# A change to a kernel

A Trainium2 kernel in raw Bass. Each change is traced through the code before it is run; then its result is given, and at the end why.

## The inputs

From the reference program:

~~~python
D_MODEL = 1024
BATCH = 1
SEQ = 512
DEPTH = 2
N_MIXERS = 2
N_LAYERS_A = (DEPTH + N_MIXERS - 1) // N_MIXERS
N_LAYERS_B = DEPTH // N_MIXERS
LRU_WIDTH = D_MODEL
LRU_HEADS = 4
LRU_HEAD_DIM = LRU_WIDTH // LRU_HEADS
CONV_WIDTH = 4
LRU_C = 8.0
MIN_RAD = 0.9
MAX_RAD = 0.999
POOL_WINDOWS = (2, 4, 8, 16)
POOL_GROUPS = len(POOL_WINDOWS)
POOL_GROUP_DIM = D_MODEL // POOL_GROUPS
D_FF = 4 * D_MODEL
N_MOD = 6
EPS = 1e-6
GRID_W = 64
HEAD_DIM = 64
NA_HEADS = 6
NA_WIN_H = 8
NA_WIN_W = 16
A_WIDTH = NA_HEADS * HEAD_DIM
MLA_HEADS = 6
MLA_Q_RANK = 256
MLA_KV_RANK = 128
MLA_NOPE = 64
MLA_ROPE = 32
MLA_QK = MLA_NOPE + MLA_ROPE
MLA_V = 64
B_WIDTH = MLA_HEADS * MLA_V
ROPE_THETA = 10000.0
Q_BLOCK = 128
CONV_GROUPS = 4
CONV_CH = CONV_GROUPS * HEAD_DIM
CONV_W = 3
C_WIDTH = CONV_CH
D_MIX = A_WIDTH + B_WIDTH + C_WIDTH
IN_SIZES = (A_WIDTH, A_WIDTH, A_WIDTH, MLA_Q_RANK, MLA_KV_RANK, MLA_ROPE, C_WIDTH, C_WIDTH, C_WIDTH)
IN_COLS = sum(IN_SIZES)
N_EXPERTS = 16
def setup_inputs(seed=0):
    out = dict(first_inputs(seed))
    for name, value in second_inputs(seed + 1).items():
        if name != "x":
            out[name + "_2"] = value
    return out
def setup_inputs(seed=0):
    import zlib
    import numpy as np
    out = dict(_drawn_inputs(seed))
    spreads = {}
    factors = {'lru_b_y': 3.88,
     'lru_b_in': 2.736,
     'lru_conv_b': 2.758,
     'lru_b_a': 8.0,
     'lru_b_x': 8.0,
     'lru_b_out': 3.597,
     'q_norm_a_2': 4.64,
     'k_norm_a_2': 5.401,
     'cq_norm_2': 4.184,
     'q_norm_b_2': 4.882,
     'k_norm_b_2': 4.885,
     'b_router_2': 5.633}
    for name, (base, spread) in spreads.items():
        noise = np.random.default_rng([zlib.crc32(name.encode()), seed]).standard_normal(out[name].shape)
        drawn = base * np.exp(spread * noise) if base else spread * noise
        out[name] = jnp.asarray(drawn.astype(out[name].dtype))
    for name, factor in factors.items():
        out[name] = (out[name] * factor).astype(out[name].dtype)
    return out
~~~

## The kernel

This version passes the check below. Parts that the changes do not touch are left out, as marked.

~~~python
from contextlib import ExitStack
import concourse.bass as bass
from concourse import mybir
F32 = mybir.dt.float32
U32 = mybir.dt.uint32
ACT = mybir.ActivationFunctionType
ALU = mybir.AluOpType
AX = mybir.AxisListType
P = 128
D = 1024
S = 512
KC = D // P
TC = S // P
FF = 4096
FC = FF // P
DEPTH = 2
EPS = 1e-6
WINDOWS = (2, 4, 8, 16)
PAD = 16
GRID = 64
NA_HEADS, HD = 6, 64
A_W = NA_HEADS * HD
RPB_H, RPB_W = 15, 31
TOEP = 2 * GRID - 1
B_HEADS, QK, NOPE, ROPE, VD = 6, 96, 64, 32, 64
QR, KVR = 256, 128
CONV = 256
EXPERTS, CAP, EFF = 16, 64, 1024
SLOT = 4096
GELU_C = 0.7978845608028654
VROWS = 35
DVE_LAYER = 173
ROW_A = dict(norm_mix_g=0, norm_ffn_g=16, lru_b_y=32, lru_b_in=40, lru_conv_w=48, lru_conv_b=80,
             lru_b_a=88, lru_b_x=96, lru_lambda=104, lru_b_out=112, pool_scale=120)
B_MOD, B_FINAL, B_C, B_ROWS = 0, 96, 104, 112
G_MIX, G_FFN, G_OUT, G_CQ, G_CKV, G_CONV, G_QA, G_KA = 0, 8, 16, 24, 26, 27, 33, 34
C_ID, C_FLIP, C_MASK, C_COS, C_SIN, C_INV, C_N = 0, 128, 256, 320, 384, 448, 512
class Chain:
    def __init__(self, eng, sem):
        self.eng, self.sem, self.n, self.loops = eng, sem, 0, []
    def value(self):
        v = self.n
        for reg, per in self.loops:
            v = reg * per + v
        return v
    def __call__(self, ins):
        self.n += 1
        ins.then_inc(self.sem, 1)
        self.eng.wait_ge(self.sem, self.value())
    def enter(self, reg, per):
        self.loops.append((reg, per))
        return self.n
    def leave(self, n0, count):
        reg, per = self.loops.pop()
        assert self.n - n0 == per, (self.n - n0, per)
        self.n = n0 + per * count
class Settle:
    def __init__(self, eng, sem):
        self.eng, self.sem = eng, sem
    def __call__(self):
        self.eng.sem_inc(self.sem, 1)
    def wait_ge(self, sem, value):
        self.eng.wait_ge(sem, value)
        if not isinstance(value, int):
            self()
def R1_IN(s, f):
    if s:
        return 16 * (f + 1)
    return 16 * (f + 1) + (112 if f >= 2 else 0) + (48 if f >= 7 else 0)
def one(ap):
    return ap.rearrange("p a n -> p (a n)")
def program(nc, a, out):
    with ExitStack() as ctx:
        def sb(name, shape, dt=F32):
            return ctx.enter_context(nc.sbuf_tensor(name, shape, dt))
        def sem(name):
            return ctx.enter_context(nc.semaphore(name))
        arena = sb("arena", [P, 50176])
        def at(lo, n, pat=None, **kw):
            v = arena[:, lo:lo + n]
            return v.rearrange(pat, **kw) if pat else v
        ps = ctx.enter_context(nc.psum_tensor("ps", [P, 8, 512], F32))
# ... lines 83 to 85 left out
        vrow = sb("vrow", [P, 3, P])
        vA = sb("vA", [P, P])
        vB = sb("vB", [P, B_ROWS])
        v2 = sb("v2", [P, DEPTH * VROWS])
        modc = sb("modc", [P, 96])
        small = sb("small", [P, 16, 8])
        qkg = sb("qkg", [P, 2, DEPTH, QK])
        wr = sb("wr", [P, DEPTH, KC, EXPERTS])
# ... lines 94 to 115 left out
        R = 32768
# ... lines 117 to 123 left out
        W = R + 11776
# ... lines 125 to 163 left out
        toep = nc.dram_tensor("toep", (DEPTH, NA_HEADS * RPB_H * TOEP), F32, kind="Internal").ap()
        xn_dram = nc.dram_tensor("xn_rows", (S, D), F32, kind="Internal").ap()
# ... lines 166 to 168 left out
        names = """const_in vecB_in vecA_in vec2_in x_in toep_zero rpb_in toep_out
          vec_T vec_cols xr_T x_done cond_t cond mod_sum mod_ps mod_cols
          sq_done ss_done inv_done rstd_done hn_part h_done
          lam lru_const
# ... lines 173 to 183 left out
        sm = {n: sem(n) for n in names}
# ... lines 185 to 192 left out
        F_FFN = ([3, 3, 3, 2], [8, 7, 7, 6])
        O_FFN = (0, 1)
        R1_FILLS = (12, 11, 11, 10)
        USES = [9, 9, 17, 17, 18, 18]
# ... lines 197 to 205 left out
            def fill(s, dst, src):
                if fills[s] >= 1:
                    sp.wait_ge(r1_used[s], fills[s])
                fills[s] += 1
                sp.dma_start(dst, src).then_inc(r1_in[s], 16)
            def k_rows(w, c0, c1, k0=0, k1=KC):
                return w.rearrange("(k p) n -> p k n", p=P)[:, k0:k1, c0:c1]
            def slot(s, k):
                return ring1[s].rearrange("p (k n) -> p k n", k=k)
# ... lines 215 to 233 left out
            def ffn(l):
                f0, o = F_FFN[l], O_FFN[l]
                settle()
                with sp.Fori(0, 2) as i:
                    for b in range(4):
                        s = (o + b) % 4
                        sp.wait_ge(r1_used[s], i + f0[s])
                        sp.dma_start(slot(s, KC), a["ffn_w1"][l].rearrange("(k p) n -> p k n", p=P)
                                     [:, :, bass.ds(i * 2048 + 512 * b, 512)]).then_inc(r1_in[s], 16)
                settle()
                with sp.Fori(0, 2) as i:
                    for b in range(4):
                        s = (o + b) % 4
                        sp.wait_ge(r1_used[s], i + (f0[s] + 2))
                        sp.dma_start(slot(s, FC), a["ffn_w2"][l].rearrange("(k p) n -> p k n", p=P)
                                     [:, :, bass.ds(i * 512 + P * b, P)]).then_inc(r1_in[s], 16)
# ... lines 250 to 275 left out
                def bias_tiles(h, i):
                    src = toep[bass.ds(l, 1), bass.ds(h * (RPB_H * TOEP), RPB_H * TOEP)]
                    for q in range(2):
                        view = bass.AP(src.tensor, src.offset + (1 - q) * TOEP, [[1, GRID], [1, 13 * TOEP + GRID]])
                        sp.dma_start(bias[i][q * GRID:(q + 1) * GRID].rearrange("p r n -> p (r n)")
                                     [:, 0:13 * TOEP + GRID], view).then_inc(bias_in[i], 16)
# ... lines 282 to 312 left out
                def half(e):
                    return e // 2 if isinstance(e, int) else pair_i
# ... lines 315 to 323 left out
        def _(act):
            settle = Settle(act, sm["settled"])
            def A(out, in_, *args, **kw):
                if settling:
                    settle()
                return nc.scalar.activation(out, in_, *args, **kw)
# ... lines 330 to 344 left out
            def second_vectors(l):
                o = l * VROWS
                for n, r, k in (("norm_mix_2", G_MIX, 8), ("norm_ffn_2", G_FFN, 8), ("out_norm_2", G_OUT, 8),
                                ("cq_norm_2", G_CQ, 2), ("ckv_norm_2", G_CKV, 1)):
                    act.dma_start(vrow[o + r:o + r + k, 2, :],
                                  a[n][l].rearrange("(r p) -> r p", p=P)).then_inc(sm["vec2_in"], 16)
                act.dma_start(vrow[o + G_CONV:o + G_CONV + 6, 2, :],
                              a["conv_w_2"][l].rearrange("w (r p) -> (w r) p", p=P)).then_inc(sm["vec2_in"], 16)
                for n, r in (("q_norm_a_2", G_QA), ("k_norm_a_2", G_KA)):
                    for i in range(2):
                        act.dma_start(vrow[o + r:o + r + 1, 2, HD * i:HD * i + HD],
                                      a[n][l:l + 1, :]).then_inc(sm["vec2_in"], 16)
            act.wait_ge(sm["vec_cols"], 1)
            A(small[:, 0, :], vB[:, B_C:B_C + 8], ACT.Tanh, scale=0.5).then_inc(sm["cond_t"], 1)
            for k in range(KC):
                act.wait_ge(sm["xr_T"], k + 1)
                A(xT[:, k, :], ps[:, k % 4, :], ACT.Copy).then_inc(sm["x_done"], 1)
            act.wait_ge(sm["vec_T"], 2)
            A(vA[:, :], ps[:, 4, 0:P], ACT.Copy).then_inc(sm["vec_cols"], 1)
            act.wait_ge(sm["vec_cols"], 2)
            A(small[:, 1, :], vA[:, 104:112], ACT.Abs).then_inc(sm["lam"], 1)
            act.wait_ge(sm["lam"], 1)
            A(small[:, 2, :], small[:, 1, :], ACT.Exp, scale=-1.0).then_inc(sm["lam"], 1)
            A(small[:, 3, :], vA[:, 88:96], ACT.Copy, scale=0.5).then_inc(sm["lru_const"], 1)
            A(small[:, 4, :], vA[:, 96:104], ACT.Copy, scale=0.5).then_inc(sm["lru_const"], 1)
            def second_tables():
                for l in range(DEPTH):
# ... lines 372 to 383 left out
            def norm(u):
                for k in range(KC):
                    act.wait_ge(sm["x_done"], 8 * u + k + 1)
                    A(squares[u][:, k, :], xT[:, k, :], ACT.Square).then_inc(sm["sq_done"], 1)
                act.wait_ge(sm["inv_done"], u + 1)
                A(tmp[1], tmp[0], ACT.Sqrt).then_inc(sm["rstd_done"], 1)
                if u == 4:
                    return
                l, g, sh = u // 2, 5 + u, (0, 3)[u % 2]
                for k in range(KC):
                    act.wait_ge(sm["hn_part"], 8 * u + k + 1)
                    dst = hp[:, k, PAD:] if u == 2 else hT[:, k, :]
                    A(dst, hT[:, k, :], ACT.Identity, scale=small[:, g, k:k + 1],
                      bias=modc[:, l * 48 + sh * 8 + k:l * 48 + sh * 8 + k + 1]).then_inc(sm["h_done"], 1)
            norm(0)
            second_tables()
            settling.append(1)
            with act.Fori(0, 2) as i:
                for b in range(4):
                    c, t = i * 4 + b, tmp[2 + b % 2]
                    act.wait_ge(sm["y_ps"], c + 1)
                    A(one(gelu_b[:, bass.ds(c, 1), :]), ps[:, b, :], ACT.Identity,
                      bias=vA[:, bass.ds(c + 32, 1)]).then_inc(sm["y_sb"], 1)
                    act.wait_ge(sm["y_sb"], c + 1)
                    A(t, one(gelu_b[:, bass.ds(c, 1), :]), ACT.Square).then_inc(sm["y_sq"], 1)
# ... lines 409 to 412 left out
            def x_in(c, b):
                act.wait_ge(sm["xi_ps"], c + 1)
                A(one(xr[:, bass.ds(c, 1), 3:515]), ps[:, b, :], ACT.Identity,
                  bias=vA[:, bass.ds(c + 40, 1)]).then_inc(sm["xi_sb"], 1)
            def gates(c, j):
                t, n0 = tmp[2 + j], c * 3
                act.wait_ge(sm["gate_ps"], c + 1)
                A(t, ps[:, 2 + 2 * j, :], ACT.Tanh, scale=0.5, bias=small[:, 3, bass.ds(c, 1)]).then_inc(sm["gate_act"], 1)
                act.wait_ge(sm["gate_act"], n0 + 1)
                A(one(xr[:, bass.ds(c, 1), 0:512]), t, ACT.Tanh, scale=small[:, 10, bass.ds(c, 1)],
                  bias=small[:, 10, bass.ds(c, 1)]).then_inc(sm["gate_act"], 1)
                act.wait_ge(sm["gate_free"], c + 1)
                A(tmp[4 + j], ps[:, 3 + 2 * j, :], ACT.Tanh, scale=0.5, bias=small[:, 4, bass.ds(c, 1)]).then_inc(sm["gate_act"], 1)
            act.wait_ge(sm["lru_const"], 3)
            for j in range(2):
# ... lines 428 to 442 left out
            def ffn(l):
                with act.Fori(0, 2) as i:
                    for b, j in ((b, j) for b in range(4) for j in range(4)):
                        c = i * 16 + (4 * b + j)
                        act.wait_ge(sm["f1_ps"], c + (l * 32 + 1))
                        if j == 3:
                            act.sem_inc(r1_used[(O_FFN[l] + b) % 4], 1)
                        act.wait_ge(sm["u_free"], c + (l * 32 + 3))
                        A(tmp[2 + j % 2], ps[:, j, :], ACT.Relu).then_inc(sm["relu_done"], 1)
# ... lines 452 to 463 left out
                def norm2(w):
                    for t in range(TC):
                        if w == 1:
                            act.wait_ge(sm["x_added"], l * 8 + (2 * t + 2))
                        A(xn[:, t, :], x_tok[:, t, :], ACT.Square, accum_out=st[:, t:t + 1]).then_inc(sm["n_ss"], 1)
                    act.wait_ge(sm["n_inv"], l * 2 + (w + 1))
                    A(st[:, 8:12], st[:, 4:8], ACT.Sqrt).then_inc(sm["n_rstd"], 1)
                    for k in range(KC):
                        act.wait_ge(sm["xt_ps"], l * 16 + (8 * w + k + 1))
                        A(hnT[:, k, :], ps[:, 4 + k % 2, :], ACT.Copy,
                          scale=gain[:, (G_MIX, G_FFN)[w] + k:(G_MIX, G_FFN)[w] + k + 1]).then_inc(sm["hn_ready"], 1)
# ... lines 475 to 480 left out
                def head_root(i):
                    act.wait_ge(sm["qk_ss"], l * 2 + (i + 1))
                    A(st[:, 48:96], st[:, 48:96], ACT.Sqrt).then_inc(sm["qk_r"], 1)
# ... lines 484 to 510 left out
                def stage(kind, p, dp, steps):
                    for i in steps:
                        act.wait_ge(sm["st_T"], l * 18 + p * (2, 4)[kind] + ((0, 6)[kind] + (2, 4)[kind] * dp + i + 1))
                        if kind == 0:
                            for rows, h in ((slice(0, P), 0),) if i == 0 else ((slice(0, HD), 0), (slice(HD, P), 1)):
                                ins = A((qT, kT)[i][rows, h, :], ps[rows, 4 + i, :], ACT.Copy,
                                        scale=gain[rows, G_QA + i:G_QA + i + 1])
                            ins.then_inc(sm["st_copied"], 1)
                        else:
                            A((qT, kT)[i // 2][0:QK, i % 2, :], ps[0:QK, 4 + i % 2, :], ACT.Copy).then_inc(sm["st_copied"], 1)
                    if steps[-1] == (1, 3)[kind]:
                        act.sem_inc(sm["stage_free"], 1)
# ... lines 523 to 568 left out
        def _(dve):
            V = nc.vector
# ... lines 571 to 578 left out
            dve.wait_ge(sm["cond_t"], 1)
            cond = small[:, 13, :]
            chain(V.scalar_tensor_tensor(small[:, 14, :], small[:, 0, :], 1.0, vB[:, B_C:B_C + 8], add, mul))
            V.tensor_scalar(cond, small[:, 14, :], 0.5, None, mul).then_inc(sm["cond"], 1)
            dve.wait_ge(sm["cond"], 1)
            for j in range(2):
                for half in range(2):
                    dve.wait_ge(r1_in[2 * j + half], 16)
                    w = ring1[2 * j + half].rearrange("p (k n) -> p k n", k=4)
                    for kk in range(4):
                        k = 4 * half + kk
                        if k == 0:
                            ins = V.tensor_scalar(acc0[j], w[:, kk, :], cond[:, 0:1], None, mul)
                        else:
                            ins = V.scalar_tensor_tensor(acc0[j], w[:, kk, :], cond[:, k:k + 1], acc0[j], mul, add)
                        if kk == 3:
                            ins.then_inc(r1_used[2 * j + half], 1)
                            dve.wait_ge(r1_used[2 * j + half], 1)
                        else:
                            chain(ins)
            def mod_columns(n):
                l, j = divmod(n, 6)
                dve.wait_ge(sm["mod_ps"], n + 1)
                V.tensor_tensor(modc[:, 8 * n:8 * n + 8], ps[:, 7, 8 * n:8 * n + 8], vB[:, 8 * n:8 * n + 8], add) \
                    .then_inc(sm["mod_cols"], 1)
                if j in (1, 4):
                    dve.wait_ge(sm["mod_cols"], n + 1)
                    u = 2 * l + (j == 4)
                    g = (0, 16)[j == 4] + 8 * l
                    V.scalar_tensor_tensor(small[:, 5 + u, :], modc[:, 8 * n:8 * n + 8], 1.0, vA[:, g:g + 8], add, mul) \
                        .then_inc(sm["gain_done"], 1)
            def mean_square(u):
                dve.wait_ge(sm["ss_done"], u + 1)
                chain(V.tensor_scalar(tmp[0], ps[:, 6, :], 1.0 / D, EPS, mul, add))
                V.reciprocal(tmp[0], tmp[0]).then_inc(sm["inv_done"], 1)
            def norm(u):
                if u not in (0, 2):
                    mean_square(u)
                dve.wait_ge(sm["rstd_done"], u + 1)
                for k in range(KC):
                    if u < 4:
                        V.tensor_tensor(hT[:, k, :], xT[:, k, :], tmp[1], mul).then_inc(sm["hn_part"], 1)
                    else:
                        V.scalar_tensor_tensor(hT[:, k, :], xT[:, k, :], vB[:, B_FINAL + k:B_FINAL + k + 1],
                                               tmp[1], mul, mul).then_inc(sm["fin_done"], 1)
            mean_square(0)
            dve.wait_ge(sm["vec_cols"], 2)
            dve.wait_ge(sm["lam"], 2)
            e, z, z2, q = small[:, 2, :], small[:, 11, :], small[:, 12, :], small[:, 14, :]
            chain(V.tensor_scalar(z, e, 2.0, None, add))
            chain(V.reciprocal(z, z))
            chain(V.tensor_tensor(z, z, e, mul))
            chain(V.tensor_tensor(z2, z, z, mul))
            chain(V.tensor_scalar(q, z2, 1.0 / 15, None, mul))
            for n in (13, 11, 9, 7, 5, 3):
                chain(V.scalar_tensor_tensor(q, q, 1.0 / n, z2, add, mul))
            chain(V.scalar_tensor_tensor(q, q, 1.0, z, add, mul))
            chain(V.tensor_scalar(z2, vA[:, 104:112], -1.0, 0.0, mul, ALU.max))
            chain(V.scalar_tensor_tensor(z, q, 2.0, z2, mul, add))
            V.tensor_scalar(small[:, 10, :], z, -2.0, None, mul).then_inc(sm["lru_const"], 1)
            mod_columns(0)
            mod_columns(1)
            dve.wait_ge(sm["gain_done"], 1)
            V.memset(xr[:, :, 0:3], 0.0)
            norm(0)
            with dve.Fori(0, 2) as i:
                n0 = chain.enter(i, 4)
                for b in range(4):
                    c, t = i * 4 + b, tmp[2 + b % 2]
                    g = one(gelu_b[:, bass.ds(c, 1), :])
                    dve.wait_ge(sm["y_sq"], c + 1)
                    chain(V.tensor_scalar(t, t, 0.044715, 1.0, mul, add))
                    V.tensor_tensor(t, t, g, mul).then_inc(sm["y_arg"], 1)
                    dve.wait_ge(sm["y_tanh"], c + 1)
                    V.scalar_tensor_tensor(g, t, 1.0, g, add, mul)
                chain.leave(n0, 2)
            mod_columns(2)
            dve.wait_ge(sm["vec_T"], 3)
            V.tensor_copy(v2[:, :], ps[:, 4, 0:DEPTH * VROWS]).then_inc(sm["vec_cols"], 1)
            def conv(c):
                dve.wait_ge(sm["xi_sb"], c + 1)
                o = one(xc[:, bass.ds(c, 1), :])
                chain(V.tensor_scalar(o, one(xr[:, bass.ds(c, 1), 0:512]), vA[:, bass.ds(c + 48, 1)],
                                      vA[:, bass.ds(c + 80, 1)], mul, add))
                for w in range(1, 4):
                    ins = V.scalar_tensor_tensor(o, one(xr[:, bass.ds(c, 1), w:w + 512]), vA[:, bass.ds(c + (48 + 8 * w), 1)],
                                                 o, mul, add)
                    if w < 3:
                        chain(ins)
                    else:
                        ins.then_inc(sm["conv_done"], 1)
            def recur(h, j):
                c = h * 2 + j
                T = one(xr[:, bass.ds(c, 1), 0:512])
                v = one(gate_v[:, bass.ds(c, 1), :])
                dve.wait_ge(sm["gate_ps"], h * 2 + 2)
                dve.wait_ge(sm["gate_act"], c * 3 + 3)
                V.scalar_tensor_tensor(v, tmp[4 + j], 1.0, one(xc[:, bass.ds(c, 1), :]), add, mul) \
                    .then_inc(sm["gate_free"], 1)
                dve.wait_ge(sm["gate_free"], c + 3)
                chain(V.tensor_scalar(tmp[0], T, -1.0, 1.0, mul, add))
                chain(V.reciprocal(tmp[0], tmp[0]))
                V.tensor_tensor(v, v, tmp[0], mul)
                chain(V.scalar_tensor_tensor(one(xc[:, bass.ds(c, 1), :]), T, 1.0, tmp[0], add, mul))
                V.tensor_scalar(T, T, -1.0, 1e-30, mul, ALU.max).then_inc(sm["neg_done"], 1)
            conv(0)
            conv(1)
            with dve.Fori(0, 2) as h:
                n0 = chain.enter(h, 12)
                conv(h * 2 + 2)
                conv(h * 2 + 3)
                dve.wait_ge(sm["conv_done"], h * 2 + 4)
                recur(h, 0)
                recur(h, 1)
                chain.leave(n0, 2)
            mod_columns(3)
            conv(6)
            conv(7)
            dve.wait_ge(sm["conv_done"], 8)
            for h in (2, 3):
                recur(h, 0)
                recur(h, 1)
            mod_columns(4)
            with dve.Fori(0, KC) as c:
                n0 = chain.enter(c, 2)
                h, v = one(xr[:, bass.ds(c, 1), 0:512]), one(gate_v[:, bass.ds(c, 1), :])
                dve.wait_ge(sm["sqrt_done"], c + 1)
                chain(V.tensor_tensor(v, v, h, mul))
                chain(V.tensor_tensor_scan(h, one(xc[:, bass.ds(c, 1), :]), v, 0.0, mul, add))
                V.scalar_tensor_tensor(one(hT[:, bass.ds(c, 1), :]), h, 0.5, one(gelu_b[:, bass.ds(c, 1), :]), mul, mul).then_inc(sm["z_done"], 1)
                chain.leave(n0, KC)
            for c in range(KC):
                dve.wait_ge(sm["wo_ps"], c + 1)
                t = tmp[2 + c % 2]
                chain(V.tensor_scalar(t, ps[:, c % 4, :], vA[:, 112 + c:113 + c], modc[:, 16 + c:17 + c], add, mul))
                V.tensor_tensor(xT[:, c, :], xT[:, c, :], t, add).then_inc(sm["x_done"], 1)
            for s in (1, 2):
                dve.sem_inc(r1_used[s], 1)
            def ffn(l):
                with dve.Fori(0, 8) as i:
                    for j in range(4):
                        c = i * 4 + j
                        dve.wait_ge(sm["relu_done"], c + (32 * l + 1))
                        V.tensor_tensor(one(u2[:, bass.ds(c, 1), :]), tmp[2 + j % 2], ps[:, j, :], mul).then_inc(sm["u_free"], 1)
                if l == 0:
                    mod_columns(6)
                    mod_columns(7)
                    mod_columns(8)
                else:
                    mod_columns(11)
                    dve.wait_ge(sm["mod_cols"], 12)
                with dve.Fori(0, 2) as i:
                    for b in range(4):
                        c = i * 4 + b
                        x = one(xT[:, bass.ds(c, 1), :])
                        dve.wait_ge(sm["f2_ps"], c + (8 * l + 1))
                        dve.sem_inc(r1_used[(O_FFN[l] + b) % 4], 1)
                        V.scalar_tensor_tensor(x, ps[:, b, :], modc[:, bass.ds(c + (48 * l + 40), 1)], x, mul, add) \
                            .then_inc(sm["x_done"], 1)
            mod_columns(5)
            norm(1)
            ffn(0)
            mean_square(2)
            chain(V.tensor_tensor(small[:, 9, :], modc[:, 64:72], vA[:, 120:128], mul))
            V.memset(hp[:, :, 0:PAD], 0.0)
            for i in range(2):
                V.memset(pw[i][:, :, 0:PAD], 0.0)
            norm(2)
            mod_columns(9)
            mod_columns(10)
            for g, win in enumerate(WINDOWS):
                dve.wait_ge(sm["h_done"], 16 + 2 * g + 2)
                if g >= 1:
                    dve.wait_ge(sm["pool_done"], g)
                src = x0 = hp[:, 2 * g:2 * g + 2, :]
                w, n = 1, 0
                while w < win:
                    dst = pw[n % 2]
                    chain(V.tensor_tensor(dst[:, :, PAD:], src[:, :, PAD:], src[:, :, PAD - w:PAD + S - w], add))
                    src, w, n = dst, 2 * w, n + 1
                inv = const[:, C_INV + 16 * g:C_INV + 16 * g + 16].unsqueeze(1).to_broadcast([P, 2, 16])
                V.scalar_tensor_tensor(hT[:, 2 * g:2 * g + 2, 16:], src[:, :, PAD + 16:], 1.0 / win,
                                       x0[:, :, PAD + 16:], mul, sub)
                chain(V.tensor_tensor(src[:, :, PAD:PAD + 16], src[:, :, PAD:PAD + 16], inv, mul))
                V.tensor_tensor(hT[:, 2 * g:2 * g + 2, 0:16], src[:, :, PAD:PAD + 16], x0[:, :, PAD:PAD + 16], sub) \
                    .then_inc(sm["pool_done"], 1)
            for c in range(KC):
                dve.wait_ge(sm["wp_ps"], c + 1)
                V.scalar_tensor_tensor(xT[:, c, :], ps[:, c % 4, :], small[:, 9, c:c + 1], xT[:, c, :], mul, add) \
                    .then_inc(sm["x_done"], 1)
            dve.sem_inc(r1_used[0], 1)
            norm(3)
            ffn(1)
            norm(4)
            for t in range(TC):
                for half in range(2):
                    n = 2 * t + half
                    dve.wait_ge(sm["fin_T"], n + 1)
                    ins = V.tensor_copy(x_tok[:, t, 512 * half:512 * half + 512], ps[:, n % 4, :])
                    ins.then_inc(sm["fin_copied"], 1)
            dve.wait_ge(sm["fin_copied"], 8)
            chain(V.memset(st[:, 156:157], 0.0))
            V.tensor_copy(st[:, 157:158], st[:, 156:157]).then_inc(sm["x_ready"], 16)
            with dve.Fori(0, DEPTH) as l:
                c0 = chain.enter(l, DVE_LAYER)
                gain = st[:, 96:96 + VROWS]
                def norm2(w):
                    dve.wait_ge(sm["n_ss"], l * 8 + (4 * w + 4))
                    chain(V.tensor_scalar(st[:, 4:8], st[:, 0:4], 1.0 / D, EPS, mul, add))
                    V.reciprocal(st[:, 4:8], st[:, 4:8]).then_inc(sm["n_inv"], 1)
                    dve.wait_ge(sm["n_rstd"], l * 2 + (w + 1))
                    for t in range(TC):
                        V.tensor_scalar(xn[:, t, :], x_tok[:, t, :], st[:, 8 + t:9 + t], None, mul).then_inc(sm["xn_done"], 1)
                norm2(0)
                dve.wait_ge(sm["proj_copied"], l * 16 + 16)
                chain(V.tensor_tensor(p3sq, p3[:, :, 0:384], p3[:, :, 0:384], mul))
                V.tensor_reduce(st[:, 16:20], p3sq[:, :, 0:QR], AX.X, add)
                chain(V.tensor_reduce(st[:, 20:24], p3sq[:, :, QR:], AX.X, add))
                V.tensor_scalar(st[:, 16:20], st[:, 16:20], 1.0 / QR, EPS, mul, add)
                chain(V.tensor_scalar(st[:, 20:24], st[:, 20:24], 1.0 / KVR, EPS, mul, add))
                V.reciprocal(st[:, 16:24], st[:, 16:24]).then_inc(sm["c_ss"], 1)
                dve.wait_ge(sm["c_r"], l + 1)
                for t in range(TC):
                    V.tensor_scalar(p3[:, t, 0:QR], p3[:, t, 0:QR], st[:, 24 + t:25 + t], None, mul)
                    V.tensor_scalar(p3[:, t, QR:384], p3[:, t, QR:384], st[:, 28 + t:29 + t], None, mul).then_inc(sm["c_normed"], 1)
                for h in range(B_HEADS):
                    ins = V.tensor_copy(kb[:, :, h, NOPE:], p3[:, :, 384:416])
                ins.then_inc(sm["kr_copied"], 1)
# ... lines 807 to 865 left out
                        def out_tile(i):
                            hh, t = divmod(i, 4)
                            dve.wait_ge(sm["o_ps"], n + (i + 1))
                            if kind == 0:
                                dst = one(qk[:, t:t + 1, bass.ds(p * 128 + 64 * hh, 64)])
                            else:
                                dst = one(qb[:, t, bass.ds(p * 2 + hh, 1), 0:VD])
                            V.tensor_scalar(dst, ps[:, 6 + i % 2, 0:64], st[:, 144 + i:145 + i], None, mul) \
                                .then_inc(sm["o_done"], 1)
# ... lines 875 to 985 left out
        def _(pe):
# ... lines 987 to 999 left out
            tr(ps[:, 4, 0:P], vrow[:, 0, :], ident).then_inc(sm["vec_T"], 1)
            def mod_sum(n):
                src = acc0[n] if n < 2 else mod_acc[n % 2]
                if n >= 1:
                    pe.wait_ge(sm["mod_cols"], n)
                if n < 2:
                    pe.wait_ge(r1_used[2 * n + 1], 1)
                else:
                    pe.wait_ge(sm["mod_sum"], n - 1)
                for k in range(KC):
                    ins = mm(ps[:, 7, 8 * n + k:8 * n + k + 1], src[:, P * k:P * k + P], ones[:, 0:1], start=True, stop=True)
                ins.then_inc(sm["mod_ps"], 1)
            def norm(u):
                for k in range(KC):
                    pe.wait_ge(sm["sq_done"], 8 * u + k + 1)
                    ins = mm(ps[:, 6, :], ones[:, :], squares[u][:, k, :], start=(k == 0), stop=(k == KC - 1))
                ins.then_inc(sm["ss_done"], 1)
            def dense(name, slots, fill, u, freed, base=0):
                if u is None:
                    pe.wait_ge(r1_in[slots[0]], 16 * (fill + 1))
                    w = ring1[slots[0]].rearrange("p (k n) -> p k n", k=KC)
                    for k in range(KC):
                        pe.wait_ge(sm["z_done"], k + 1)
                        for c in range(4):
                            ins = mm(ps[:, c, :], w[:, k, P * c:P * c + P], hT[:, k, :], start=(k == 0), stop=(k == KC - 1))
                            if k == KC - 1:
                                ins.then_inc(sm[name], 1)
                for c in range(4 if u is None else 0, KC):
                    s = slots[c // 4]
                    if c % 4 == 0:
                        pe.wait_ge(r1_in[s], 16 * (fill + 1))
                    if c >= 4:
                        pe.wait_ge(sm[freed], base + c - 3)
                    w = ring1[s].rearrange("p (k n) -> p k n", k=KC)
                    for k in range(KC):
                        if c == 0:
                            pe.wait_ge(sm["h_done"], 8 * u + k + 1)
                        ins = mm(ps[:, c % 4, :], w[:, k, P * (c % 4):P * (c % 4) + P], hT[:, k, :],
                                 start=(k == 0), stop=(k == KC - 1))
                    ins.then_inc(sm[name], 1)
            norm(0)
            mod_sum(0)
            mod_sum(1)
            dense("y_ps", (0, 1), 1, 0, "y_sb")
            mod_sum(2)
            n = DEPTH * VROWS
            pe.wait_ge(sm["vec2_in"], 16 * DEPTH * 10)
            tr(ps[:, 4, 0:n], vrow[0:n, 2, :], ident[0:n, 0:n]).then_inc(sm["vec_T"], 1)
            pe.wait_ge(sm["y_sb"], 8)
            pe.wait_ge(sm["vec_cols"], 3)
            def x_in(c):
                s = 2 + c // 4
                if c % 4 == 0:
                    pe.wait_ge(r1_in[s], 32)
                if c >= 2:
                    pe.wait_ge(sm["xi_sb"], c - 1)
                w = ring1[s].rearrange("p (k n) -> p k n", k=KC)
                for k in range(KC):
                    ins = mm(ps[:, c % 2, :], w[:, k, P * (c % 4):P * (c % 4) + P], hT[:, k, :],
                             start=(k == 0), stop=(k == KC - 1))
                ins.then_inc(sm["xi_ps"], 1)
            wg = ring1[0].rearrange("p (g h i n) -> p g h i n", g=2, h=4, i=2)
            def gates(c):
                h, j = divmod(c, 2)
                if c == 0:
                    pe.wait_ge(r1_in[0], R1_IN(0, 2))
                pe.wait_ge(sm["conv_done"], 2 * h + 2)
                if c >= 2:
                    pe.wait_ge(sm["gate_act"], 3 * (c - 1))
                for g in range(2):
                    for i in range(2):
                        ins = mm(ps[:, 2 + 2 * (c % 2) + g, :], wg[:, g, h, i, P * j:P * j + P], xc[:, 2 * h + i, :],
                                 start=(i == 0), stop=(i == 1))
                ins.then_inc(sm["gate_ps"], 1)
            x_in(0)
            x_in(1)
            for h in range(4):
                for j in range(2):
                    if h < 3:
                        x_in(2 * h + 2 + j)
                for j in range(2):
                    gates(2 * h + j)
                if h == 1:
                    mod_sum(3)
            mod_sum(4)
            pe.wait_ge(sm["gate_act"], 24)
            dense("wo_ps", (1, 2), 2, None, "x_done", 8)
            def ffn(l):
                f0, o = F_FFN[l], O_FFN[l]
                def first(i):
                    for b in range(4):
                        s = (o + b) % 4
                        pe.wait_ge(r1_in[s], i * 16 + R1_IN(s, f0[s]))
                        w = ring1[s].rearrange("p (k n) -> p k n", k=KC)
                        for j in range(4):
                            pe.wait_ge(sm["u_free"], i * 16 + (32 * l + 4 * b + j + 1))
                            for k in range(KC):
                                if b == 0 and j == 0:
                                    pe.wait_ge(sm["h_done"], 8 * (2 * l + 1) + k + 1)
                                ins = mm(ps[:, j, :], w[:, k, P * j:P * j + P], hT[:, k, :], start=(k == 0), stop=(k == KC - 1))
                            ins.then_inc(sm["f1_ps"], 1)
                if l == 0:
                    first(0)
                    mod_sum(6)
                    first(1)
                    mod_sum(7)
                    mod_sum(8)
                else:
                    with pe.Fori(0, 2) as i:
                        first(i)
                    mod_sum(11)
                pe.wait_ge(sm["u_free"], 32 * l + 36)
                with pe.Fori(0, 2) as i:
                    for b in range(4):
                        s = (o + b) % 4
                        pe.wait_ge(r1_in[s], i * 16 + R1_IN(s, f0[s] + 2))
                        pe.wait_ge(sm["x_done"], i * 4 + (16 + 16 * l + b - 3))
                        w = ring1[s].rearrange("p (k n) -> p k n", k=FC)
                        for f in range(FC):
                            ins = mm(ps[:, b, :], w[:, f, :], u2[:, f, :], start=(f == 0), stop=(f == FC - 1))
                        ins.then_inc(sm["f2_ps"], 1)
            mod_sum(5)
            norm(1)
            ffn(0)
            norm(2)
            mod_sum(9)
            mod_sum(10)
            pe.wait_ge(r1_in[0], R1_IN(0, 7))
            wp = ring1[0][:, 0:2048].rearrange("p (g i n) -> p g i n", g=4, i=2)
            for c in range(KC):
                g, j = divmod(c, 2)
                pe.wait_ge(sm["pool_done"], g + 1)
                if c >= 4:
                    pe.wait_ge(sm["x_done"], 24 + c - 3)
                for i in range(2):
                    ins = mm(ps[:, c % 4, :], wp[:, g, i, P * j:P * j + P], hT[:, 2 * g + i, :], start=(i == 0), stop=(i == 1))
                ins.then_inc(sm["wp_ps"], 1)
            norm(3)
            ffn(1)
            norm(4)
            for t in range(TC):
                for half in range(2):
                    n = 2 * t + half
                    if n >= 4:
                        pe.wait_ge(sm["fin_copied"], n - 3)
                    for k in range(4):
                        pe.wait_ge(sm["fin_done"], 4 * half + k + 1)
                        ins = tr(ps[:, n % 4, P * k:P * k + P], hT[:, 4 * half + k, P * t:P * t + P], ident)
                    ins.then_inc(sm["fin_T"], 1)
            pe.wait_ge(sm["gains_in"], 16 * 8)
            with pe.Fori(0, DEPTH) as l:
                def norm2(w):
                    pe.wait_ge(sm["xn_done"], l * 8 + (4 * w + 4))
                    for k in range(KC + w):
                        if k >= 2:
                            pe.wait_ge(sm["hn_ready"], l * 16 + (8 * w + k - 1))
                        if k < KC:
                            for t in range(TC):
                                ins = tr(ps[:, 4 + k % 2, P * t:P * t + P], xn[:, t, P * k:P * k + P], ident)
                            ins.then_inc(sm["xt_ps"], 1)
                        if w == 1 and k >= 1:
                            pe.wait_ge(sm["hn_ready"], l * 16 + (8 + k))
                            ins = mm(ps[0:EXPERTS, 6, :], wr_l[:, k - 1, :], hnT[:, k - 1, :], start=(k == 1), stop=(k == KC))
                    if w == 1:
                        ins.then_inc(sm["lg_ps"], 1)
                def landed(s, n):
                    pe.wait_ge(r2_in[s], l * R2_IN[s] + 16 * n)
                def used(s, name, value):
                    pe.wait_ge(sm[name], value)
                    pe.sem_inc(r2_used[s], 1)
                norm2(0)
                pe.wait_ge(sm["hn_ready"], l * 16 + 8)
                for j in range(4):
                    n = 384 if j < 3 else 416
# ... lines 1174 to 1238 left out
                    def scores(i):
                        hh, t = divmod(i, 4)
                        if kind == 0:
                            q, k = qT[:, 0], kT[:, hh]
                        else:
                            q, k = (x[0:QK, hh] for x in (qT, kT))
                        mm(ps[:, i % 2, :], q[:, P * t:P * t + P], k, start=True, stop=True).then_inc(sm["s_ps"], 1)
# ... lines 1246 to 1313 left out
                with pe.Fori(0, EXPERTS // 2) as i:
                    for b in range(2):
# ... lines 1316 to 1321 left out
                        pe.wait_ge(sm["xs_ready"], n + 1)
                        def halves(bank, lhs, s, first, last):
                            if s < 2 or s >= 6:
                                r2 = l * R2_IN[s] + i * 16 + R2_BASE[s]
                            else:
                                r2 = l * R2_IN[s] + i * 32 + (16 * b + R2_BASE[s])
                            pe.wait_ge(r2_in[s], r2)
                            wv = ring2[s].rearrange("p (k n) -> p k n", k=4)
                            for k in range(4):
                                for half in range(2):
                                    ins = mm(ps[CAP * half:CAP * half + CAP, bank, :], lhs(k), wv[:, k, 512 * half:512 * half + 512],
                                             start=(first and k == 0), stop=(last and k == 3))
                            return ins
                        for m, (bank, name) in enumerate(((2 * b, "g_ps"), (2 * b + 1, "u_ps"))):
# ... lines 1336 to 1351 left out
        def _(pool):
            G = nc.gpsimd
            waits = Settle(pool, sm["settled"])
            chain = Chain(waits, sm["pool_step"])
            mul, add = ALU.mult, ALU.add
            cond = small[:, 13, :]
            waits.wait_ge(sm["cond"], 1)
            def mod_blocks(l, j0, pairs, done):
                with pool.Fori(0, pairs) as i:
                    n0 = chain.enter(i, 28)
                    for b in range(2):
                        n = 6 * l + j0 + b
                        col = i * (2 * D) + (j0 + b) * D
                        def load(k):
                            pool.dma_start(mod_in[k % 2], a["w_mod"][l][P * k:P * k + P, bass.ds(col, D)]) \
                                .then_inc(mod_in_s[k % 2], 16)
# ... lines 1368 to 1370 left out
                        for k in range(KC):
# ... lines 1372 to 1378 left out
                            if k > 0:
# ... lines 1380 to 1382 left out
                                else:
                                    ins.then_inc(sm["mod_sum"], 1)
                    chain.leave(n0, pairs)
            mod_blocks(0, 2, 2, 0)
# ... lines 1387 to 1407 left out
                def gather(e, b, k):
                    G.tensor_copy(get_c[b][:, :], get_i[0:CAP, e:e + 1] if isinstance(e, int) else get_i[0:CAP, bass.ds(e, 1)]) \
                        .then_inc(sm["get_col"], 1)
                    waits.wait_ge(sm["get_col"], k)
                    G.indirect_dma_start(out=xg[b][0:CAP], out_offset=None, in_=xn_dram,
                                         in_offset=bass.IndirectOffsetOnAxis(ap=get_c[b][:, 0:1], axis=0)).then_inc(got[b], 16)
                def scatter(e, b):
                    n = l * 16 + e
                    G.tensor_copy(put_c[b][:, :], put_i[:, e:e + 1] if isinstance(e, int) else put_i[:, bass.ds(e, 1)]) \
                        .then_inc(sm["put_col"], 1)
                    waits.wait_ge(sm["put_col"], n + 1)
                    waits.wait_ge(sm["ye_done"], n + 1)
                    G.indirect_dma_start(out=out_rows, out_offset=bass.IndirectOffsetOnAxis(ap=put_c[b][:, 0:1], axis=0),
                                         in_=ye[b], in_offset=None, compute_op=add).then_inc(put[b], 16)
                def scattered(e, b):
                    waits.wait_ge(put[b], l * 128 + 16 + (e - b) * 8)
                    pool.sem_inc(sm["put_free"], 1)
# ... lines 1425 to 1435 left out
def constants():
# ... lines 1437 to 1441 left out
    col = GRID - 1 - p % GRID
    first = np.clip(col - 8, 0, GRID - 16)
    j = np.arange(GRID)
    c[:, C_MASK:C_MASK + GRID] = np.where((j >= first[:, None]) & (j < first[:, None] + 16), 0, -1e30)
    half = ROPE // 2
    inv = np.float32(10000.0) ** (-np.arange(half, dtype=np.float32) / np.float32(half))
# ... lines 1448 to 1454 left out
_INS = ["x", "c", "w_mod", "b_mod", "norm_mix_g", "norm_ffn_g", "lru_w_y", "lru_b_y", "lru_w_in", "lru_b_in",
# ... lines 1456 to 1460 left out
def kernel(**inputs):
# ... lines 1462 to 1466 left out
    for name in _INS:
        arr = np.ascontiguousarray(inputs[name])
        arrays[f"in_{name}"] = arr
        aps[name] = nc.dram_tensor(f"in_{name}", arr.shape, mybir.dt.from_np(arr.dtype), kind="ExternalInput").ap()
    arrays["consts"] = constants()
    aps["consts"] = nc.dram_tensor("consts", (P, C_N), F32, kind="ExternalInput").ap()
    out = nc.dram_tensor("out", (1, S, D), F32, kind="ExternalOutput").ap()
# ... lines 1474 to 1477 left out
~~~

## The check

Each version is built for the chip and then run in the instruction-level simulator with its race detector on. The run must end, and the outputs must be finite and agree with the reference within bounds. A version can fail by a data race, a semaphore race, a deadlock, NaN or inf, wrong values, a read of memory that it has not written, or a refusal by the build. The simulator fills memory that was never written with NaN and refuses most reads of bytes that still belong to an earlier tile.

## Change 1, to the kernel above

~~~diff
--- before.py
+++ after.py
@@ -612,7 +612,7 @@
                 chain(V.tensor_scalar(tmp[0], ps[:, 6, :], 1.0 / D, EPS, mul, add))
                 V.reciprocal(tmp[0], tmp[0]).then_inc(sm["inv_done"], 1)
             def norm(u):
-                if u not in (0, 2):
+                if u >= 3:
                     mean_square(u)
                 dve.wait_ge(sm["rstd_done"], u + 1)
                 for k in range(KC):
@@ -698,7 +698,6 @@
             for h in (2, 3):
                 recur(h, 0)
                 recur(h, 1)
-            mod_columns(4)
             with dve.Fori(0, KC) as c:
                 n0 = chain.enter(c, 2)
                 h, v = one(xr[:, bass.ds(c, 1), 0:512]), one(gate_v[:, bass.ds(c, 1), :])
@@ -721,9 +720,10 @@
                         dve.wait_ge(sm["relu_done"], c + (32 * l + 1))
                         V.tensor_tensor(one(u2[:, bass.ds(c, 1), :]), tmp[2 + j % 2], ps[:, j, :], mul).then_inc(sm["u_free"], 1)
                 if l == 0:
+                    mod_columns(5)
                     mod_columns(6)
                     mod_columns(7)
-                    mod_columns(8)
+                    dve.wait_ge(sm["mod_cols"], 8)
                 else:
                     mod_columns(11)
                     dve.wait_ge(sm["mod_cols"], 12)
@@ -735,17 +735,19 @@
                         dve.sem_inc(r1_used[(O_FFN[l] + b) % 4], 1)
                         V.scalar_tensor_tensor(x, ps[:, b, :], modc[:, bass.ds(c + (48 * l + 40), 1)], x, mul, add) \
                             .then_inc(sm["x_done"], 1)
-            mod_columns(5)
+            mean_square(1)
+            mod_columns(4)
             norm(1)
             ffn(0)
             mean_square(2)
-            chain(V.tensor_tensor(small[:, 9, :], modc[:, 64:72], vA[:, 120:128], mul))
             V.memset(hp[:, :, 0:PAD], 0.0)
             for i in range(2):
                 V.memset(pw[i][:, :, 0:PAD], 0.0)
             norm(2)
+            mod_columns(8)
             mod_columns(9)
-            mod_columns(10)
+            dve.wait_ge(sm["mod_cols"], 10)
+            chain(V.tensor_tensor(small[:, 9, :], modc[:, 64:72], vA[:, 120:128], mul))
             for g, win in enumerate(WINDOWS):
                 dve.wait_ge(sm["h_done"], 16 + 2 * g + 2)
                 if g >= 1:
@@ -767,6 +769,7 @@
                 V.scalar_tensor_tensor(xT[:, c, :], ps[:, c % 4, :], small[:, 9, c:c + 1], xT[:, c, :], mul, add) \
                     .then_inc(sm["x_done"], 1)
             dve.sem_inc(r1_used[0], 1)
+            mod_columns(10)
             norm(3)
             ffn(1)
             norm(4)
@@ -1081,7 +1084,6 @@
                     gates(2 * h + j)
                 if h == 1:
                     mod_sum(3)
-            mod_sum(4)
             pe.wait_ge(sm["gate_act"], 24)
             dense("wo_ps", (1, 2), 2, None, "x_done", 8)
             def ffn(l):
@@ -1100,10 +1102,10 @@
                             ins.then_inc(sm["f1_ps"], 1)
                 if l == 0:
                     first(0)
+                    mod_sum(5)
+                    first(1)
                     mod_sum(6)
-                    first(1)
                     mod_sum(7)
-                    mod_sum(8)
                 else:
                     with pe.Fori(0, 2) as i:
                         first(i)
@@ -1118,12 +1120,12 @@
                         for f in range(FC):
                             ins = mm(ps[:, b, :], w[:, f, :], u2[:, f, :], start=(f == 0), stop=(f == FC - 1))
                         ins.then_inc(sm["f2_ps"], 1)
-            mod_sum(5)
             norm(1)
+            mod_sum(4)
             ffn(0)
             norm(2)
+            mod_sum(8)
             mod_sum(9)
-            mod_sum(10)
             pe.wait_ge(r1_in[0], R1_IN(0, 7))
             wp = ring1[0][:, 0:2048].rearrange("p (g i n) -> p g i n", g=4, i=2)
             for c in range(KC):
@@ -1134,6 +1136,7 @@
                 for i in range(2):
                     ins = mm(ps[:, c % 4, :], wp[:, g, i, P * j:P * j + P], hT[:, 2 * g + i, :], start=(i == 0), stop=(i == 1))
                 ins.then_inc(sm["wp_ps"], 1)
+            mod_sum(10)
             norm(3)
             ffn(1)
             norm(4)
~~~

### Trace

1. Hunks in order.
 - DVE `norm`: `mean_square` runs inside only for u >= 3.
 - DVE: `mod_columns(4)` leaves the gap between the last `recur` and the scan loop (ps bank 7, modc 32:40, small row 6).
 - DVE `ffn(0)` middle: columns 6, 7, 8 become 5, 6, 7 plus a wait `mod_cols` >= 8.
 - DVE before `ffn(0)`: `mod_columns(5)` is replaced by `mean_square(1)`, `mod_columns(4)`. After `norm(2)`: columns 8 and 9, a wait for 10, then the small row 9 product, moved from before the memsets.
 - DVE: `mod_columns(10)` now stands before `norm(3)`.
 - PE: `mod_sum(4)` moves behind `norm(1)`, 5/6/7 go into `ffn(0)`, 8/9 follow `norm(2)`, and 10 follows the wp loop.

2. Is each mean square still computed once? Explicit calls exist for 0, 1 and 2; `norm(3)` and `norm(4)` call it inside. `inv_done` therefore climbs 1, 2, 3, 4, 5 in order, and ACT's `inv_done >= u + 1` is met by the right one. The number of `chain` calls is unchanged and none moved into or out of a Fori, so 4, 12 and 2 per trip still hold.

3. Program order of the pair, n by n. `mod_sum(n)` waits `mod_cols >= n`; `mod_columns(n)` waits `mod_ps >= n + 1`.
 - PE sequence: 0, 1, 2, 3, wo, norm(1), 4, first(0), 5, first(1), 6, 7, second half, norm(2), 8, 9, wp, 10, norm(3), ffn(1) with 11.
 - DVE sequence: 0, 1, 2, 3, scan, wo update, mean_square(1), 4, norm(1), u loop, 5, 6, 7, x update, mean_square(2), norm(2), 8, 9, pool, wp update, 10, norm(3), ffn(1) with 11.
 Both lists ascend without a gap, so every semaphore value names one column block.

4. Deadlock around n = 4? DVE `mean_square(1)` needs `ss_done` 2, which PE gives in `norm(1)`, before `mod_sum(4)`. `mod_sum(4)` needs `mod_cols` 4, given by column 3 during the LRU phase, and Pool's `mod_sum` at 3. DVE then sees `mod_ps` 5 and proceeds to `norm(1)`. ACT's Sqrt for u = 1 waits only for `inv_done` 2, already on its way. No cycle.

5. Deadlock in `ffn(0)`? PE `mod_sum(5)` needs `mod_cols` 5, already given before `norm(1)` on DVE. `mod_sum(6)` needs 6, that is DVE's `mod_columns(5)`, which stands after the u loop of 32 `relu_done` waits. That loop needs all 32 `f1_ps`, and PE issues `first(1)` before `mod_sum(6)`. Had 6 stood between the halves it would hang; it does not. `mod_sum(7)` needs 7, from `mod_columns(6)`. Then PE's second half starts, and DVE is past its wait at 8.

6. n = 8, 9, 10. `mod_sum(8)` needs 8, reached in `ffn(0)`. `mod_sum(9)` needs 9, from DVE after its `norm(2)`, which depends on ACT and on PE's earlier `norm(2)` only. `mod_sum(10)` needs 10; the DVE pool loop and wp updates wait on `pool_done`, `h_done` and `wp_ps`, and PE issues all eight `wp_ps` before `mod_sum(10)`. `mod_sum(11)` needs 11, from `mod_columns(10)` before `norm(3)`. Closed.

7. Are modc values ready for their readers?
 - LRU gate, 16:24: n = 2, untouched.
 - `norm(1)` on ACT: bias modc 24:32 (n = 3) and scale small row 6 (n = 4, u = 1).
 - FFN gate of layer 0, `c + 40`: n = 5. DVE computes it and then waits `mod_cols` 8 before the x loop.
 - `norm(2)`: bias 48:56 (n = 6), gain row 7 (n = 7, u = 2), both finished in `ffn(0)`.
 - Row 9 reads 64:72, n = 8, behind the wait for 10, and `chain` settles it before the wp loop reads it.
 - `norm(3)`: bias 72:80 (n = 9), gain row 8 (n = 10, u = 3), written before it.
 - FFN gate of layer 1, 88:96: n = 11, unchanged.

8. Row 6 deserves a harder look. The gain write increments `gain_done`, and no DVE wait for `gain_done` 2 stands before `norm(1)`. Could ACT read row 6 before the write lands? ACT waits `hn_part` 9, incremented by a DVE multiply issued after the gain. The Trainium skill's TensorE page calls the DVE queue strict FIFO, and the VectorE page says the next op does not start until the pipe empties, though it denies that this makes a same-engine read-after-write safe. Here the reader is ACT, held by the completion of a later DVE instruction. The kernel depends on exactly this form in the `p3[:, t, 0:QR]` scale: it has no increment, and its successor's `c_normed` covers it. DVE's `norm(1)` multiply does not read row 6, so no same-engine read is exposed. Before `norm(1)`, DVE also waits on `rstd_done` 2. For row 8, `mean_square(3)` with its chained op lies between as well. Row 7 sits behind the x loop.

9. Did the removed `mod_columns(4)` order something for the scan loop? Its wait `mod_ps` 5 showed PE past all gates and x_in matmuls. The scan loop writes hT, read by x_in. `conv(7)` already waited `xi_sb` 8, and ACT raises that after `xi_ps` 8, so those reads are finished. The gates read xc, which DVE only rewrites after `gate_ps`, up to 8 in the last `recur`. The loop writes xr and gate_v at c after `sqrt_done` c + 1. The unchained `V.tensor_tensor(v, v, tmp[0], mul)` of `recur(3, 1)` is followed by a chained op, so its write is settled.

10. PSUM bank 7. The PSUM page makes TensorE writing and VectorE reading the same bank and quadrant together a collision. PE writes block n only after `mod_cols` n, which is the completion of the previous DVE read, and DVE reads after `mod_ps` n + 1. The moved sums share time with DVE work on banks 0 to 3 or 6 only.

11. mod_acc lifetime. `mod_sum(4)` and the rest read mod_acc later than before. The Pool guard against overwriting lies in the partly omitted `mod_blocks`, so it is not judged. The passing kernel reads block 5 after the wo phase and blocks up to 11 during `ffn(1)`, through the same two buffers, so these phases already hold live accumulators. The sums stay in order, so a wait counting `mod_ps` or `mod_cols` is merely later.

12. hp and pw memsets lose the chained row 9 op in front of them. They do not read row 9, and their own reader, the pool loop, comes after `norm(2)` and two column blocks. `r1_used[0]` is still incremented once, before `mod_columns(10)`.

13. Weighing: the order, counts and data readiness close for every block. The riskiest new access is ACT's read of small row 6 just after `mod_columns(4)`, closed by `act.wait_ge(sm["hn_part"], 8 * u + k + 1)` on a later DVE completion. The remaining doubt is Pool's unseen guard. The forecast is a pass.

Verdict before the run: it passes the check (chance of passing: 91 in 100).

### Result

The version passed the check.

## Why change 1 passed

A near version deadlocked:

~~~text
DeadlockException: Deadlock detected!
simulate(): machine quiescent with 5 timeline(s) still parked — deadlock:
  Core 0: ACT waits for PE, PE waits for DVE, DVE waits for ACT.
  The program has branches, so an instruction said to be still to come may never run.
  Core 0: ACT is stuck at I-1008 (RegisterAlu, just before kernel.py:329): f1_ps (Sem140) is 16 and must be >= 17. PE I-4506 (Matmult, kernel.py:1101) would add 1, but comes 17 instructions after I-4480, where PE is stuck; 31 more instructions would add to it.
[cut]
~~~

From that version to this one:

~~~diff
--- before.py
+++ after.py
@@ -1104,6 +1104,6 @@
                     first(0)
                     mod_sum(5)
+                    first(1)
                     mod_sum(6)
-                    first(1)
                     mod_sum(7)
                 else:
~~~

The fragile place is `mod_sum(6)` in PE's `ffn(0)`. It waits `mod_cols` >= 6. After the change the sixth increment comes from DVE's `mod_columns(5)`, which now stands after the loop of 8 x 4 = 32 `relu_done` waits. That loop needs all 32 `f1_ps` increments, 16 from `first(0)` and 16 from `first(1)`. PE issues `first(1)` before `mod_sum(6)`, so the loop can end and column block 5 can follow.

The near version puts `mod_sum(6)` ahead of `first(1)`. Its message shows `f1_ps` at 16 with ACT needing 17, and the PE matmul that would add one still to come. The three-way wait is ACT on PE, PE on DVE, DVE on ACT. That PE stands at the `mod_cols` wait of `mod_sum(6)` is likely; the message names only I-4480.

The kernel before the change had `mod_sum(6)` between the halves safely, because DVE ran `mod_columns(5)` before `norm(1)`. `mod_sum(5)` may stand anywhere between `mod_sum(4)` and `mod_sum(6)`, since `mod_columns(4)` is issued before DVE enters `ffn(0)`.

The deciding rule comes from the code: PE may wait only for a column block that DVE reaches without needing PE's later work. The other blocks keep the same ascending order on both engines.

On a chip. No chip run of this version is shown, and a pass in the simulator leaves that open.

The trace in hindsight. The forecast was right. Step 5 decided it: it traced the u loop with its 32 waits, placed `first(1)` before `mod_sum(6)`, and said that 6 between the halves would hang, which the near run then showed. Step 8 closed the read of small row 6 through `hn_part` 9, the completion of a later DVE instruction; the run reported no race there. Step 11 rested on left-out lines of `mod_blocks` and guessed that the later reads of `mod_acc` only delay Pool. The pass settles that doubt for the simulator, with no race and no deadlock reported there.

To carry over. When a producer and consumer pair that shares an ordered counter is moved across a loop, check for each wait whether the engine that must raise the counter first needs work the waiting engine issues later. Here that meant comparing where `mod_columns(n - 1)` stands on DVE with where `mod_sum(n)` stands between PE's two `first` halves.
